# A change to a kernel

A Trainium2 kernel in Tile for eight cores. Each change is traced through the code before it is run; then its result is given, and at the end why.

## The inputs

From the reference program:

~~~python
D_MODEL = 1024
BATCH = 1
SEQ = 256
DEPTH = 1
CONV_DIM = D_MODEL
CONV_WIDTH = 31
GMLP_DIM = D_MODEL
GMLP_HEADS = 8
GMLP_HEAD_DIM = GMLP_DIM // GMLP_HEADS
CHUNK = 128
N_EXPERTS = 32
TOP_K = 4
D_EXPERT = D_MODEL
SWIGLU_ALPHA = 1.702
SWIGLU_LIMIT = 7.0
MOE_BLOCK = 256
LN_EPS = 1e-5
DEEPNORM_ALPHA = (2.0 * DEPTH) ** 0.25
DEEPNORM_BETA = (8.0 * DEPTH) ** -0.25
N_MOD = 6
IN_WIDTHS = (CONV_DIM, CONV_DIM, GMLP_DIM, GMLP_DIM, D_MODEL, D_MODEL)
IN_DIM = sum(IN_WIDTHS)
IN_SPLITS = tuple(int(s) for s in np.cumsum(IN_WIDTHS)[:-1])
kernel_name = "conformer_gmlp_moe_deepnorm_block"
_first_inputs = setup_float32
_narrow_inputs = setup_float32
~~~

The reference program's inputs, by name, type and shape, before any split over the cores:

~~~text
x: bfloat16 [1, 256, 1024]
c: bfloat16 [1, 1024]
w_ada: bfloat16 [1, 1024, 6144]
b_ada: bfloat16 [1, 6144]
w_in: bfloat16 [1, 1024, 6144]
b_in: bfloat16 [1, 6144]
conv_w: bfloat16 [1, 31, 1024]
conv_b: bfloat16 [1, 1024]
ln_a_g: bfloat16 [1, 1024]
ln_a_b: bfloat16 [1, 1024]
w_pa: bfloat16 [1, 1024, 1024]
b_pa: bfloat16 [1, 1024]
ln_v_g: bfloat16 [1, 1024]
ln_v_b: bfloat16 [1, 1024]
w_s: bfloat16 [1, 8, 128, 128]
b_s: bfloat16 [1, 8, 128]
w_pb: bfloat16 [1, 1024, 1024]
b_pb: bfloat16 [1, 1024]
w_out: bfloat16 [1, 1024, 1024]
b_out: bfloat16 [1, 1024]
post1_g: bfloat16 [1, 1024]
post1_b: bfloat16 [1, 1024]
w_router: bfloat16 [1, 1024, 32]
b_router: bfloat16 [1, 32]
w_up: bfloat16 [1, 32, 1024, 2048]
b_up: bfloat16 [1, 32, 2048]
w_down: bfloat16 [1, 32, 1024, 1024]
b_down: bfloat16 [1, 32, 1024]
post2_g: bfloat16 [1, 1024]
post2_b: bfloat16 [1, 1024]
~~~

## The kernel

This version passes the check below. Parts that the changes do not touch are left out, as marked.

~~~python
import numpy as np
import ml_dtypes
from concourse import bass, mybir
F32 = mybir.dt.float32
BF16 = mybir.dt.bfloat16
ACT = mybir.ActivationFunctionType
OP = mybir.AluOpType
AXX = mybir.AxisListType.X
EIGHT = ("core_a", "core_b", "hbm")
FOUR = ("core_a", "core_b")
ALPHA = 2.0 ** 0.25
EPS = 1e-5
LIMIT = 7.0
SW_ALPHA = 1.702
NE = 16
KT = 8
CW = 31
def input_shard_spec():
    return {
        "c": (None, EIGHT),
        "w_ada": (None, EIGHT, None),
        "conv_w": (None, None, EIGHT),
        "conv_b": (None, EIGHT),
        "ln_a_g": (None, EIGHT),
        "ln_a_b": (None, EIGHT),
        "ln_v_g": (None, EIGHT),
        "ln_v_b": (None, EIGHT),
        "w_s": (None, EIGHT, None, None),
        "b_s": (None, EIGHT, None),
        "w_pa": (None, EIGHT, None),
        "w_pb": (None, EIGHT, None),
        "w_up": (None, "hbm", None, None),
        "b_up": (None, "hbm", None),
        "w_down": (None, "hbm", FOUR, None),
        "b_down": (None, "hbm", None),
    }
def _tables():
    i = np.arange(128)
    ident = np.eye(128)
    sel = np.zeros((128, 2, 32))
    for b in range(2):
        for p in range(128):
            sel[p, b, 2 * (p % 16) + b] = 1.0
    mask = (i[:, None] <= i[None, :]).astype(np.float64)
    rsel = np.zeros((128, 2, 128))
    for h in range(2):
        for m in range(128):
            rsel[2 * (m // 32) + h, h, m] = 1.0
    bf = np.concatenate([ident, sel.reshape(128, 64), mask, rsel.reshape(128, 256)], axis=1)
    blk = (i[:, None] % 32 == i[None, :] % 32) / 1024.0
    f32 = blk
    return bf.astype(ml_dtypes.bfloat16), f32.astype(np.float32)
def kernel(tc, ins, outs):
    nc = tc.nc
    V, S, T, G = nc.vector, nc.scalar, nc.tensor, nc.gpsimd
    tb_np, tf_np = _tables()
    tab_b = nc.inline_tensor(tb_np, name="tab_b")
    tab_f = nc.inline_tensor(tf_np, name="tab_f")
    pid = nc.sync.partition_id()
    col = nc.sync.snap(pid * 128)
    qcol = nc.sync.snap((pid // 2) * 256)
    tok = nc.sync.snap(pid * 32)
    from contextlib import ExitStack
    with ExitStack() as top:
        per = top.enter_context(tc.sbuf_pool(name="per", bufs=1))
        w1 = top.enter_context(tc.sbuf_pool(name="w1", bufs=4))
        mix = ExitStack()
        mix.enter_context(
            tc.manual_schedule(
                engines={
                    mybir.EngineType.PE,
                    mybir.EngineType.Pool,
                    mybir.EngineType.DVE,
                    mybir.EngineType.Activation,
                }
            )
        )
        mx = mix.enter_context(tc.sbuf_pool(name="mx", bufs=1))
        wk4 = mix.enter_context(tc.sbuf_pool(name="wk4", bufs=4))
        wk = mix.enter_context(tc.sbuf_pool(name="wk", bufs=2))
        ps = mix.enter_context(tc.psum_pool(name="ps", bufs=7))
        def P(pool, shape, dt, name):
            return pool.tile(shape, dt, name=name)
        def bank(shape, dt, name):
            return ps.tile(shape, dt, name=name, tag="bank")
        cB = P(per, [128, 576], BF16, "cB")
        cF = P(per, [128, 128], F32, "cF")
        ident = cB[:, 0:128]
        mask = cB[:, 192:320]
        blk = cF[:, 0:128]
        def selb(b):
            return cB[:, 128 + 32 * b : 160 + 32 * b]
        e1 = P(mx, [128, 8, 16], F32, "e1")
        e1b = P(mx, [128, 8, 32], F32, "e1b")
        e2 = P(mx, [128, 8, 8], F32, "e2")
        eg = P(mx, [128, 2, 256], BF16, "eg")
        e3a = P(mx, [128, 2, 1024], BF16, "e3a")
        e3b = P(mx, [128, 2, 1024], BF16, "e3b")
        e5 = P(per, [128, 8, 256], BF16, "e5")
        e6 = P(per, [32, 8, 16], BF16, "e6")
        e7 = P(per, [128, 2, 1024], BF16, "e7")
        e8 = P(per, [128, 8, 256], BF16, "e8")
        recvs = [e1, e1b, e2, eg, e3a, e3b, e5, e6, e7, e8]
        cc = top.enter_context(
            tc.collective(replica_groups=[list(range(8))], shared_outs=[t[:] for t in recvs], sems=10)
        )
        sem_of = {id(t): cc.sems[i] for i, t in enumerate(recvs)}
        def send(dst, src, **kw):
            sem = sem_of[id(dst)]
            n = cc.remote_dma_broadcast_einops(dst[:], src, remote_sem=sem, **kw)
            cc.wait_inc(sem, n, acquire=[dst[:]])
        chain = []
        def bulk(out, in_, depth=3, after=None):
            h = nc.sync.dma_start(out=out, in_=in_)
            if after is not None:
                tc.add_manual_dep(
                    h.ins,
                    after.ins.name,
                    mybir.DependencyInfo(mybir.DependencyClass.Sync, mybir.DependencyReason.DATA),
                )
            elif len(chain) >= depth:
                tc.add_manual_dep(
                    h.ins,
                    chain[-depth].ins.name,
                    mybir.DependencyInfo(mybir.DependencyClass.Sync, mybir.DependencyReason.DATA),
                )
            chain.append(h)
        ccol = P(mx, [128, 1], BF16, "ccol")
        nc.sync.dma_start(out=ccol[:], in_=ins["c"][:, :].rearrange("o d -> d o"))
        wada = P(mx, [128, 6144], BF16, "wada")
        wada_d = ins["w_ada"][0]
        xt = P(mx, [128, 2, 1024], BF16, "xt")
        xd = ins["x"][0]
# ... lines 134 to 144 left out
        onesb = P(mx, [128, 128], BF16, "onesb")
        V.memset(onesb[:], 1.0)
        mhalf = P(per, [128, 8], F32, "mhalf")
# ... lines 148 to 154 left out
        warm = P(mx, [128, 8], F32, "warm")
# ... lines 156 to 158 left out
        wps = ps.tile([128, 512], F32, name="wps", tag="warm", bufs=1)
        def spin(n):
            for _ in range(n):
                T.matmul(wps[:], lhsT=rhsw[:, 0:128], rhs=rhsw[:], start=True, stop=True)
# ... lines 163 to 165 left out
        xve = P(mx, [128, 2], F32, "xve")
        def xstat(b):
            for h in range(2):
                V.bn_stats(xbs[:, b, h], xt[:, b, 512 * h : 512 * h + 512])
# ... lines 170 to 172 left out
        cs = P(mx, [128, 1], BF16, "cs")
# ... lines 174 to 217 left out
        cbrow = P(mx, [1, 128], BF16, "cbrow")
        nc.gpsimd.dma_start(out=cbrow[:], in_=ins["conv_b"][:, :])
        ws = P(mx, [128, 128], BF16, "ws")
        nc.gpsimd.dma_start(out=ws[:], in_=ins["w_s"][0, 0])
        bsrow = P(mx, [1, 128], BF16, "bsrow")
        nc.gpsimd.dma_start(out=bsrow[:], in_=ins["b_s"][0])
        pvec = P(mx, [8, 5, 128], BF16, "pvec")
        for i, n in enumerate(["b_out", "post1_g", "post1_b", "post2_g", "post2_b"]):
            nc.gpsimd.dma_start(out=pvec[:, i], in_=ins[n][0].rearrange("(a c) -> a c", a=8))
        wrt = P(mx, [128, KT, 32], BF16, "wrt")
        nc.gpsimd.dma_start(out=wrt[:], in_=ins["w_router"][0].rearrange("(k p) e -> p k e", p=128))
        brt = P(mx, [1, 32], BF16, "brt")
        nc.gpsimd.dma_start(out=brt[:], in_=ins["b_router"][:, :])
        bdn = P(per, [16, 1024], BF16, "bdn")
        nc.gpsimd.dma_start(out=bdn[:], in_=ins["b_down"][0])
        cT_ps = bank([128, 32], BF16, "cT_ps")
        T.transpose(cT_ps[:, 0:31], crows[:], ident[0:31, 0:31])
        cT = P(mx, [128, 32], F32, "cT")
        S.copy(cT[:, 0:31], cT_ps[:, 0:31])
        diag = P(mx, [128, CW, 128], BF16, "diag")
        for j in range(0, 6):
            S.activation(diag[:, j], ident, ACT.Copy, scale=cT[:, j : j + 1])
        aT_ps = bank([128, 64], BF16, "aT_ps")
        T.transpose(aT_ps[:], arows[:], ident[0:64, 0:64])
        aT = P(mx, [128, 64], F32, "aT")
        V.tensor_copy(aT[:], aT_ps[:])
# ... lines 244 to 274 left out
        for j in range(12, 24):
            V.tensor_scalar(diag[:, j], ident, cT[:, j : j + 1], None, OP.mult)
        def proj(s, name):
            o = bank([128, 256], F32, name)
            for i, k in enumerate((0, 2, 4, 6, 1, 3, 5, 7)):
                T.matmul(o[:], lhsT=win[:, s, k], rhs=hT[:, k], start=i == 0, stop=i == KT - 1)
            return o
        def tok_block(ap, b):
            return ap.rearrange("p (m w) -> p w m", w=2)[:, b]
        pg = proj(1, "pg")
        sg = wk4.tile([128, 256], F32, name="sg", tag="t")
# ... lines 286 to 298 left out
        ev = wk4.tile([128, 2, 128], F32, name="ev", tag="t")
        S.activation(ev[:], vp[:], ACT.Erf, scale=0.5 ** 0.5)
        vh2 = wk4.tile([128, 2, 128], F32, name="vh2", tag="t")
        V.tensor_scalar(vh2[:], vp[:], 0.5, None, OP.mult)
        zp = [bank([128, 128], F32, "zp%d" % b) for b in range(2)]
# ... lines 304 to 318 left out
        for b in range(2):
            junk = wk.tile([128, 128], F32, name="junk%d" % b, tag="junk")
            S.activation(junk[:], g2[:, b], ACT.Square, scale=1.0 / 32, accum_out=st[:, 6 + b : 7 + b])
        zc = P(mx, [128, 2, 128], F32, "zc")
        for b in range(2):
            V.tensor_scalar(zc[:, b], zp[b][:], 1.0 / 1024, 0.0, OP.mult, OP.add, accum_out=st[:, b : b + 1])
            junk = wk.tile([128, 128], F32, name="junkc%d" % b, tag="junk")
# ... lines 326 to 329 left out
        for b in range(2):
            for k in range(KT):
                T.matmul(gp[:, b], lhsT=tok_block(hT[:, k], b), rhs=win[:, 4:6, k], start=k == 0, stop=False)
            T.matmul(gp[:, b], lhsT=onesb[0:1, :], rhs=brow[:, 4:6], start=False, stop=True)
        ub = wk4.tile([128, 256], F32, name="ub", tag="t")
        V.tensor_scalar(ub[:], up[:], bin_[2], None, OP.add)
        eu = wk4.tile([128, 256], F32, name="eu", tag="t")
        S.activation(eu[:], ub[:], ACT.Erf, scale=0.5 ** 0.5)
        rT_ps = bank([128, 4], BF16, "rT_ps")
        T.transpose(rT_ps[:], rows[:], ident[0:4, 0:4])
        rT = P(mx, [128, 4], F32, "rT")
        S.copy(rT[:], rT_ps[:])
        lag, lab, lvg, lvb = [rT[:, i : i + 1] for i in range(4)]
        wc_ps = bank([128, 128], BF16, "wc_ps")
        T.transpose(wc_ps[:], ws[:], ident)
        mp2 = bank([128, 32], F32, "mp2")
        for i in range(32):
            T.matmul(mp2[:, i : i + 1], lhsT=wada[:, 2048 + 128 * i : 2176 + 128 * i], rhs=cs[:], start=True, stop=True)
        mpo2 = P(mx, [128, 32], F32, "mpo2")
        S.copy(mpo2[:], mp2[:])
        send(e1b, mpo2[:], repeat="R p f -> S p R f")
        sgo = P(mx, [128, 2, 256], BF16, "sgo")
        S.activation(sgo[:], gp[:], ACT.Sigmoid)
        tot = P(mx, [128, 8], F32, "tot")
        tot_i = V.tensor_reduce(tot[:], e2[:].rearrange("p r f -> p f r"), AXX, OP.add)
        for k in range(2, KT):
            bulk(wout[:, k], ins["w_out"][0][128 * k : 128 * k + 128, :], after=tot_i if k == 2 else None)
        bup = P(mx, [64, 128], BF16, "bup")
        for h in range(2):
            nc.sync.dma_start(
                out=bup[32 * h : 32 * h + 32, :],
                in_=ins["b_up"][0][:, bass.ds(h * 1024 + qcol, 256)].rearrange("e (h c) -> e h c", h=2),
            )
        tv = tot[:].rearrange("p (w q b) -> p w q b", w=2, q=2)
        m2 = P(mx, [128, 2, 2], F32, "m2")
        V.tensor_mul(m2[:], tv[:, :, 0], tv[:, :, 0])
        vr = P(mx, [128, 2, 2], F32, "vr")
        V.scalar_tensor_tensor(vr[:], tv[:, :, 1], EPS, m2[:], OP.add, OP.subtract)
        u2 = P(mx, [128, 256], F32, "u2")
        V.scalar_tensor_tensor(u2[:], eu[:], 1.0, ub[:], OP.add, OP.mult)
        wcT = P(mx, [128, 128], BF16, "wcT")
        V.tensor_mul(wcT[:], wc_ps[:], mask)
        rs_ps = bank([128, 128], F32, "rs_ps")
        T.matmul(rs_ps[:], lhsT=onesb[:], rhs=wcT[:], start=True, stop=True)
        bs_ps = bank([128, 128], F32, "bs_ps")
        T.matmul(bs_ps[:], lhsT=onesb[0:1, :], rhs=bsrow[:], start=True, stop=True)
        bs_sb = P(mx, [128, 128], F32, "bs_sb")
        S.activation(bs_sb[:], bs_ps[:], ACT.Copy, scale=0.5)
# ... lines 378 to 381 left out
        rstd = P(mx, [128, 2, 2], F32, "rstd")
        nmr = P(mx, [128, 2, 2], F32, "nmr")
# ... lines 384 to 390 left out
        V.scalar_tensor_tensor(nmr[:, 0], tv[:, 0, 0], -1.0, rstd[:, 0], OP.mult, OP.mult)
        def evac(i, dst, src):
            if i % 2:
                S.copy(dst, src)
            else:
                V.tensor_copy(dst, src)
        def reduce_cols(rcv, name):
            o = bank([128, KT, 32], F32, name)
            for k in range(KT):
                for b in range(2):
                    T.matmul(
                        o[:, k],
                        lhsT=rcv[:, b, 128 * k : 128 * k + 128],
                        rhs=selb(b),
                        start=b == 0,
                        stop=b == 1,
                    )
            return o
        zn = P(mx, [128, 2, 128], BF16, "zn")
        zt = [bank([128, 2, 128], BF16, "zt%d" % i) for i in range(2)]
        vh = P(mx, [128, 2, 128], BF16, "vh")
        V.tensor_scalar(zn[:, 0], zp[0][:], rstd[:, 0, 0:1], nmr[:, 0, 0:1], OP.mult, OP.add)
        S.activation(zn[:, 1], zp[1][:], ACT.Identity, bias=nmr[:, 0, 1:2], scale=rstd[:, 0, 1:2])
        for b in range(2):
            for i in range(2):
                T.transpose(zt[i][:, b], zn[:, b], ident)
        zs = wk4.tile([128, 256], F32, name="zs", tag="t")
        S.activation(zs[:], zt[0][:].rearrange("p b t -> p (b t)"), ACT.Sigmoid, bias=lab, scale=lag)
        V.scalar_tensor_tensor(nmr[:, 1], tv[:, 1, 0], -1.0, rstd[:, 1], OP.mult, OP.mult)
        zl_ = wk4.tile([128, 256], F32, name="zl_", tag="t")
        V.tensor_scalar(zl_[:], zt[1][:].rearrange("p b t -> p (b t)"), lag, lab, OP.mult, OP.add)
        sa = P(mx, [128, 256], BF16, "sa")
        V.tensor_mul(sa[:], zl_[:], zs[:])
        for b in range(2):
            S.activation(vh[:, b], g2[:, b], ACT.Identity, bias=nmr[:, 1, b : b + 1], scale=rstd[:, 1, b : b + 1])
        def partial_out(src, w, name, engs):
            yp = P(mx, [128, 2, 1024], BF16, name)
            outs_ = []
            for b in range(2):
                for n in range(2):
                    o = bank([128, 512], F32, name + "%d%d" % (b, n))
                    T.matmul(o[:], lhsT=tok_block(src, b), rhs=w[:, 512 * n : 512 * n + 512], start=True, stop=True)
                    outs_.append((engs[2 * b + n], yp[:, b, 512 * n : 512 * n + 512], o[:]))
            return yp, outs_
        ypa, evs = partial_out(sa[:], wpa, "ypa", (1, 1, 1, 0))
        mxp = bank([128, 2, 128], F32, "mxp")
        for b in range(2):
            T.matmul(mxp[:, b], lhsT=vh[:, b], rhs=wcT[:], start=True, stop=True)
        for e in evs[:3]:
            evac(*e)
        mt = wk4.tile([128, 2, 128], F32, name="mt", tag="t")
        V.tensor_mul(mt[:], mxp[:], ga_[:])
        gd = P(mx, [128, 256], BF16, "gd")
        V.tensor_add(gd[:].rearrange("p (b t) -> p b t", b=2), mt[:], gb_[:])
        evac(*evs[3])
        send(e3b, ypa[:], rearrange="R (S p) b f -> S (R p) b f")
        ypb, evs = partial_out(gd[:], wpb, "ypb", (1, 0, 1, 0))
        for e in evs:
            evac(*e)
        send(e3a, ypb[:], rearrange="R (S p) b f -> S (R p) b f")
        mods2 = P(mx, [128, 32], F32, "mods2")
        V.tensor_reduce(mods2[:], e1b[:].rearrange("p r f -> p f r"), AXX, OP.add)
        V.tensor_add(mods2[:], mods2[:], aT[:, 16:48])
        V.tensor_scalar(mods2[:, 16:24], mods2[:, 16:24], 1.0, None, OP.add)
# ... lines 455 to 468 left out
        for g in range(2):
# ... lines 470 to 478 left out
            sgT.append(t)
        def colb(c):
            return aT[:, c : c + 8].unsqueeze(2).broadcast_to([128, 8, 32])
        mc = P(mx, [128, KT, 32], F32, "mc")
# ... lines 483 to 504 left out
        ya = reduce_cols(e3b, "ya")
        t1 = P(mx, [128, KT, 32], F32, "t1")
        V.tensor_mul(t1[:], ya[:], sgT[0][:])
        V.tensor_add(t1[:], t1[:], mc[:])
        yb = reduce_cols(e3a, "yb")
        spin(4)
        t2 = P(mx, [128, KT, 32], F32, "t2")
        t2_i = V.tensor_mul(t2[:], yb[:], sgT[1][:])
        wud = ins["w_up"][0]
        wdd = ins["w_down"][0]
        def load_expert(pool, e, after=None):
            wu = pool.tile([128, KT, 512], BF16, name="wu%d" % e, tag="wu")
            wd = pool.tile([128, 2, 1024], BF16, name="wd%d" % e, tag="wd")
            src = wud[e].rearrange("(k p) c -> p k c", p=128)
            for h in range(2):
                for i in range(2):
                    bulk(
                        wu[:, 4 * i : 4 * i + 4, 256 * h : 256 * h + 256],
                        src[:, 4 * i : 4 * i + 4, bass.ds(h * 1024 + qcol, 256)],
                        after=after if h + i == 0 else None,
                    )
            for h in range(2):
                bulk(wd[:, h], wdd[e][128 * h : 128 * h + 128, :])
            return wu, wd
        wts = []
        gate_i = t2_i
        for e in range(2):
            wts.append(load_expert(w1, e, gate_i if e == 0 else None))
        mg = P(mx, [128, KT, 32], BF16, "mg")
        V.tensor_add(mg[:], t1[:], t2[:])
        yr = bank([128, 256], F32, "yr")
        for k in range(KT):
            for j in range(4):
                T.matmul(
# ... lines 539 to 541 left out
                    start=k == 0,
                    stop=k == KT - 1,
                )
        def reduce_tokens(dst, rcv):
            for j in range(4):
                for b in range(2):
                    T.matmul(
                        dst[32 * j : 32 * j + 32, :],
                        lhsT=selb(b),
                        rhs=rcv[:, b, 256 * j : 256 * j + 256],
                        start=b == 0,
                        stop=b == 1,
                    )
        def ln_stats(pool, pspool, src, acc, name, tag=None):
            sq = wk4.tile([128, 256], F32, name=name + "sq", tag="t") if pool is mx else P(pool, [128, 256], F32, name + "sq")
            o = pspool.tile([128, 3], F32, name=name + "ps", tag=tag)
            T.matmul(o[:], lhsT=epsf[0:1, 0:128], rhs=epsf[0:1, 128:131], start=True, stop=False)
            S.activation(sq[:], src, ACT.Square, accum_out=acc[:, 1:2])
            V.tensor_scalar(acc[:, 2:3], acc[:, 0:1], -1.0, None, OP.mult)
            T.matmul(o[:], lhsT=blk, rhs=acc[:], start=False, stop=True)
            m = P(pool, [128, 1], F32, name + "m")
            V.tensor_scalar(m[:], o[:, 0:1], o[:, 2:3], o[:, 1:2], OP.mult, OP.add)
            r = P(pool, [128, 1], F32, name + "r")
            G.tensor_tensor(r[:], m[:], mhalf[:, 0:1], OP.pow)
            return o[:, 0:1], r[:]
# ... lines 567 to 570 left out
        mu, rs = ln_stats(mx, ps, r1[:], a1, "l1", "bank")
# ... lines 572 to 575 left out
        V.scalar_tensor_tensor(x1[:], r1g[:], rs, p1b, OP.mult, OP.add, accum_out=a2[:, 0:1])
        mu, rs = ln_stats(mx, ps, x1[:], a2, "l2", "bank")
        hh = wk4.tile([128, 256], F32, name="hh", tag="t")
        V.scalar_tensor_tensor(hh[:], x1[:], mu, scale2, OP.subtract, OP.mult)
        h2 = P(mx, [128, 256], BF16, "h2")
        V.scalar_tensor_tensor(h2[:], hh[:], rs, shift2, OP.mult, OP.add)
        h2p = bank([128, 2, 128], BF16, "h2p")
        for h in range(2):
            T.transpose(h2p[:, h], h2[:, 128 * h : 128 * h + 128], ident)
        h2o = P(mx, [128, 256], BF16, "h2o")
        V.tensor_copy(
            h2o[:].rearrange("p (j h t) -> p h j t", j=4, h=2), h2p[:].rearrange("p h (j t) -> p h j t", j=4)
        )
        send(e5, h2o[:], repeat="R p f -> S p R f")
        bT_ps = bank([128, 64], BF16, "bT_ps")
        T.transpose(bT_ps[:], bup[:], ident[0:64, 0:64])
        bupT = P(per, [128, 64], F32, "bupT")
        V.tensor_copy(bupT[:], bT_ps[:])
        lgp = bank([32, 32], F32, "lgp")
        for k in range(KT):
            T.matmul(lgp[:], lhsT=h2o[:, 32 * k : 32 * k + 32], rhs=wrt[:, k], start=k == 0, stop=False)
        T.matmul(lgp[:], lhsT=onesb[0:1, 0:32], rhs=brt[:], start=False, stop=True)
        lg = P(mx, [32, 32], F32, "lg")
        V.tensor_copy(lg[:], lgp[:])
        m8 = P(mx, [32, 8], F32, "m8")
        V.max(m8[:], lg[:])
        nm = P(mx, [32, 1], F32, "nm")
        V.tensor_scalar(nm[:], m8[:, 0:1], -1.0, None, OP.mult)
        ex = P(mx, [32, 32], F32, "ex")
        S.activation(ex[:], lg[:], ACT.Exp, bias=nm[:])
        exm = P(mx, [32, 32], F32, "exm")
        sm = P(mx, [32, 2], F32, "sm")
        V.scalar_tensor_tensor(exm[:], lg[:], m8[:, 3:4], ex[:], OP.is_ge, OP.mult, accum_out=sm[:, 0:1])
        V.reciprocal(sm[:, 1:2], sm[:, 0:1])
        gt = P(mx, [32, 4, 32], BF16, "gt")
        V.tensor_scalar(
            gt[:], exm[:].unsqueeze(1).broadcast_to([32, 4, 32]), sm[:, 1:2], None, OP.mult
        )
        send(e6, gt[:].rearrange("p a (b e) -> p (a b) e", b=2), rearrange="R t S e -> S t R e")
        gtp = bank([16, 256], BF16, "gtp")
        for r in range(8):
            T.transpose(gtp[:, 32 * r : 32 * r + 32], e6[:, r], ident[0:32, 0:32])
        gT = P(per, [16, 256], BF16, "gT")
        V.tensor_copy(gT[:], gtp[:])
        gall = P(per, [128, NE, 256], BF16, "gall")
        for e in range(0, NE, 2):
            o = bank([128, 2, 256], F32, "go%d" % e)
            for i in range(2):
                T.matmul(
                    o[:, i],
                    lhsT=ident[0:16, e + i : e + i + 1].broadcast_to([16, 128]),
                    rhs=gT[:],
                    start=True,
                    stop=True,
                )
            evac(e // 2, gall[:, e : e + 2], o[:])
        mix.close()
        w2 = top.enter_context(tc.sbuf_pool(name="w2", bufs=4, reuse_waits="tile"))
        yps = top.enter_context(tc.psum_pool(name="yps", bufs=1, reuse_waits="tile"))
        zps = top.enter_context(tc.psum_pool(name="zps", bufs=2, reuse_waits="tile"))
        ek = top.enter_context(tc.sbuf_pool(name="ek", bufs=2, reuse_waits="tile"))
        wts += [load_expert(w1 if e < 4 else w2, e) for e in range(2, 8)]
        ya_ps = [[yps.tile([128, 512], F32, name="y%d%d" % (b, n)) for n in range(2)] for b in range(2)]
        bdq = P(per, [16, 1024], BF16, "bdq")
        G.tensor_scalar(bdq[:], bdn[:], 0.25, None, OP.mult)
        for b in range(2):
            for n in range(2):
                T.matmul(
                    ya_ps[b][n][:],
                    lhsT=tok_block(gT[:], b),
                    rhs=bdq[:, 512 * n : 512 * n + 512],
                    start=True,
                    stop=False,
                    skip_group_check=True,
                )
        for e in range(NE):
            if e >= 8:
                wts.append(load_expert(w1 if e % 8 < 4 else w2, e))
            wu, wd = wts[e]
            zg = zps.tile([128, 2, 256], F32, name="zg%d" % e, tag="zg")
            zl = zps.tile([128, 2, 256], F32, name="zl%d" % e, tag="zl")
            for half, z in ((0, zg), (1, zl)):
                for hb in range(2):
                    for k in range(KT):
                        T.matmul(
                            z[:, hb],
                            lhsT=wu[:, k, 256 * half + 128 * hb : 256 * half + 128 * hb + 128],
                            rhs=e5[:, :, 32 * k : 32 * k + 32],
                            start=k == 0,
                            stop=k == KT - 1,
                        )
            g = ek.tile([128, 2, 256], BF16, name="g%d" % e, tag="g")
            l = ek.tile([128, 2, 256], BF16, name="l%d" % e, tag="l")
            for hb in range(2):
                V.tensor_scalar(g[:, hb], zg[:, hb], bupT[:, 2 * e + hb : 2 * e + hb + 1], LIMIT, OP.add, OP.min)
                S.activation(l[:, hb], zl[:, hb], ACT.Identity, bias=bupT[:, 32 + 2 * e + hb : 33 + 2 * e + hb])
            sgm = ek.tile([128, 2, 256], BF16, name="sgm%d" % e, tag="sgm")
            S.activation(sgm[:], g[:], ACT.Sigmoid, scale=SW_ALPHA)
            V.tensor_scalar(l[:], l[:], -LIMIT, LIMIT, OP.max, OP.min)
            V.tensor_mul(g[:], g[:], sgm[:])
            V.scalar_tensor_tensor(g[:], l[:], 1.0, g[:], OP.add, OP.mult)
            a = ek.tile([128, 2, 256], BF16, name="a%d" % e, tag="a")
            V.tensor_mul(a[:], g[:], gall[:, e].unsqueeze(1).broadcast_to([128, 2, 256]))
            for b in range(2):
                for n in range(2):
                    for hb in range(2):
                        T.matmul(
                            ya_ps[b][n][:],
                            lhsT=tok_block(a[:, hb], b),
                            rhs=wd[:, hb, 512 * n : 512 * n + 512],
                            start=False,
                            stop=e == NE - 1 and hb == 1,
                            skip_group_check=True,
                        )
        yo = P(ek, [128, 2, 1024], BF16, "yo")
        for b in range(2):
            for n in range(2):
                evac(n, yo[:, b, 512 * n : 512 * n + 512], ya_ps[b][n][:])
        send(e7, yo[:], rearrange="R (S p) b f -> S (R p) b f")
        G.tensor_scalar(x1[:], x1[:], ALPHA, None, OP.mult)
        fr = zps.tile([128, 256], F32, name="fr", tag="zg")
        reduce_tokens(fr, e7)
        r2 = P(ek, [128, 256], F32, "r2")
        a3 = P(ek, [128, 3], F32, "a3")
        V.tensor_mul(r2[:], fr[:], gate2)
        V.scalar_tensor_tensor(r2[:], r2[:], 1.0, x1[:], OP.mult, OP.add, accum_out=a3[:, 0:1])
        mu, rs = ln_stats(ek, zps, r2[:], a3, "l3", "zl")
        r2g = P(ek, [128, 256], F32, "r2g")
        V.scalar_tensor_tensor(r2g[:], r2[:], mu, p2g, OP.subtract, OP.mult)
        ob = P(ek, [128, 256], BF16, "ob")
        V.scalar_tensor_tensor(ob[:], r2g[:], rs, p2b, OP.mult, OP.add)
        send(e8, ob[:], repeat="R p f -> S p R f")
        od = outs[0][0].rearrange("(r t) f -> t r f", t=32)
        for j in range(4):
            eng = nc.sync if j % 2 else nc.scalar
            eng.dma_start(out=od[:, :, 256 * j : 256 * j + 256], in_=e8[32 * j : 32 * j + 32])
~~~

## The check

Each version is built for the chip and then run in the instruction-level simulator with its race detector on. The run must end, and the outputs must be finite and agree with the reference within bounds. A version can fail by a data race, a semaphore race, a deadlock, NaN or inf, wrong values, a read of memory that it has not written, or a refusal by the build. The simulator fills memory that was never written with NaN and refuses most reads of bytes that still belong to an earlier tile. Tile gives a tile its slot at its first write; tiles of one tag take their slots in the order in which the code first writes them, while other ready work may be reordered; a deadlock over slots is found when the kernel is built. The race detector takes semaphore waits and drains, with what follows from them, as order. Queue order serves between TensorE's matmuls and transposes, except in the row-tile case below; on another engine it does not order a compute instruction's write after an earlier compute instruction's read, whatever the distance. It also counts as data races, when nothing orders them, two engines on one PSUM bank and 32-partition quadrant, reads included; two matmuls from different row tiles of one tiling mode into one bank and quadrant; and two Pool instructions in which different Q7 cores both read or both write the same 16 partitions, the cores being counted from each operand's start partition. A wait on an engine's compute instruction covers its earlier compute instructions. Most reads of SBUF or PSUM bytes last written under another tensor's name are refused, padding included.

## Change 1, to the kernel above

~~~diff
--- before.py
+++ after.py
@@ -12,7 +12,10 @@
 EPS = 1e-5
 LIMIT = 7.0
 SW_ALPHA = 1.702
-NE = 16
+NPF = 2
+NDY = 15
+NBUF = 11
+NS = NPF + NDY
 KT = 8
 CW = 31
 def input_shard_spec():
@@ -29,10 +32,7 @@
         "b_s": (None, EIGHT, None),
         "w_pa": (None, EIGHT, None),
         "w_pb": (None, EIGHT, None),
-        "w_up": (None, "hbm", None, None),
-        "b_up": (None, "hbm", None),
-        "w_down": (None, "hbm", FOUR, None),
-        "b_down": (None, "hbm", None),
+        "w_down": (None, None, FOUR, None),
     }
 def _tables():
     i = np.arange(128)
@@ -49,21 +49,39 @@
     bf = np.concatenate([ident, sel.reshape(128, 64), mask, rsel.reshape(128, 256)], axis=1)
     blk = (i[:, None] % 32 == i[None, :] % 32) / 1024.0
     f32 = blk
-    return bf.astype(ml_dtypes.bfloat16), f32.astype(np.float32)
+    e = np.arange(32)
+    par = np.zeros((2, 32, 100))
+    free = (e >= 2 * NPF).astype(np.float64)
+    for p in range(2):
+        before = (e[:, None] < e[None, :]) if p == 0 else (e[:, None] > e[None, :])
+        tri = free[:, None] * before
+        wgt = np.where(e >= 2 * NPF, 1.0, np.where(e // NPF == p, -1.0, 1.0))
+        par[p, :, 0:32] = 2 * tri - wgt[:, None]
+        par[p, :, 32:64] = tri
+        for i in range(NPF):
+            par[p, p * NPF + i, 64 + i] = 1.0
+        par[p, :, 72:72 + NDY] = np.arange(NDY)[None, :]
+        par[p, :, 96] = e
+        par[p, :, 97] = free
+        par[p, :, 98] = p - 2
+    return bf.astype(ml_dtypes.bfloat16), f32.astype(np.float32), par.astype(ml_dtypes.bfloat16)
 def kernel(tc, ins, outs):
     nc = tc.nc
     V, S, T, G = nc.vector, nc.scalar, nc.tensor, nc.gpsimd
-    tb_np, tf_np = _tables()
+    tb_np, tf_np, tp_np = _tables()
     tab_b = nc.inline_tensor(tb_np, name="tab_b")
     tab_f = nc.inline_tensor(tf_np, name="tab_f")
+    tab_p = nc.inline_tensor(tp_np, name="tab_p")
     pid = nc.sync.partition_id()
     col = nc.sync.snap(pid * 128)
     qcol = nc.sync.snap((pid // 2) * 256)
     tok = nc.sync.snap(pid * 32)
+    par = nc.sync.snap(pid % 2)
+    pre0 = nc.sync.snap((pid % 2) * NPF)
     from contextlib import ExitStack
     with ExitStack() as top:
         per = top.enter_context(tc.sbuf_pool(name="per", bufs=1))
-        w1 = top.enter_context(tc.sbuf_pool(name="w1", bufs=4))
+        w1 = top.enter_context(tc.sbuf_pool(name="w1", bufs=NPF))
         mix = ExitStack()
         mix.enter_context(
             tc.manual_schedule(
@@ -97,7 +115,7 @@
         e3a = P(mx, [128, 2, 1024], BF16, "e3a")
         e3b = P(mx, [128, 2, 1024], BF16, "e3b")
         e5 = P(per, [128, 8, 256], BF16, "e5")
-        e6 = P(per, [32, 8, 16], BF16, "e6")
+        e6 = P(per, [32, 8, 32], BF16, "e6")
         e7 = P(per, [128, 2, 1024], BF16, "e7")
         e8 = P(per, [128, 8, 256], BF16, "e8")
         recvs = [e1, e1b, e2, eg, e3a, e3b, e5, e6, e7, e8]
@@ -228,7 +246,7 @@
         nc.gpsimd.dma_start(out=wrt[:], in_=ins["w_router"][0].rearrange("(k p) e -> p k e", p=128))
         brt = P(mx, [1, 32], BF16, "brt")
         nc.gpsimd.dma_start(out=brt[:], in_=ins["b_router"][:, :])
-        bdn = P(per, [16, 1024], BF16, "bdn")
+        bdn = P(mx, [32, 1024], BF16, "bdn")
         nc.gpsimd.dma_start(out=bdn[:], in_=ins["b_down"][0])
         cT_ps = bank([128, 32], BF16, "cT_ps")
         T.transpose(cT_ps[:, 0:31], crows[:], ident[0:31, 0:31])
@@ -342,24 +360,17 @@
         lag, lab, lvg, lvb = [rT[:, i : i + 1] for i in range(4)]
         wc_ps = bank([128, 128], BF16, "wc_ps")
         T.transpose(wc_ps[:], ws[:], ident)
-        mp2 = bank([128, 32], F32, "mp2")
-        for i in range(32):
-            T.matmul(mp2[:, i : i + 1], lhsT=wada[:, 2048 + 128 * i : 2176 + 128 * i], rhs=cs[:], start=True, stop=True)
-        mpo2 = P(mx, [128, 32], F32, "mpo2")
-        S.copy(mpo2[:], mp2[:])
-        send(e1b, mpo2[:], repeat="R p f -> S p R f")
         sgo = P(mx, [128, 2, 256], BF16, "sgo")
         S.activation(sgo[:], gp[:], ACT.Sigmoid)
         tot = P(mx, [128, 8], F32, "tot")
         tot_i = V.tensor_reduce(tot[:], e2[:].rearrange("p r f -> p f r"), AXX, OP.add)
         for k in range(2, KT):
             bulk(wout[:, k], ins["w_out"][0][128 * k : 128 * k + 128, :], after=tot_i if k == 2 else None)
-        bup = P(mx, [64, 128], BF16, "bup")
+        bup = P(mx, [32, 2, 256], BF16, "bup")
         for h in range(2):
-            nc.sync.dma_start(
-                out=bup[32 * h : 32 * h + 32, :],
-                in_=ins["b_up"][0][:, bass.ds(h * 1024 + qcol, 256)].rearrange("e (h c) -> e h c", h=2),
-            )
+            nc.sync.dma_start(out=bup[:, h], in_=ins["b_up"][0][:, bass.ds(h * 1024 + qcol, 256)])
+        tpar = P(mx, [32, 100], BF16, "tpar")
+        nc.sync.dma_start(out=tpar[:], in_=tab_p[bass.ds(par, 1)].rearrange("o e c -> (o e) c"))
         tv = tot[:].rearrange("p (w q b) -> p w q b", w=2, q=2)
         m2 = P(mx, [128, 2, 2], F32, "m2")
         V.tensor_mul(m2[:], tv[:, :, 0], tv[:, :, 0])
@@ -409,8 +420,8 @@
         zn = P(mx, [128, 2, 128], BF16, "zn")
         zt = [bank([128, 2, 128], BF16, "zt%d" % i) for i in range(2)]
         vh = P(mx, [128, 2, 128], BF16, "vh")
-        V.tensor_scalar(zn[:, 0], zp[0][:], rstd[:, 0, 0:1], nmr[:, 0, 0:1], OP.mult, OP.add)
-        S.activation(zn[:, 1], zp[1][:], ACT.Identity, bias=nmr[:, 0, 1:2], scale=rstd[:, 0, 1:2])
+        for b in range(2):
+            V.tensor_scalar(zn[:, b], zp[b][:], rstd[:, 0, b : b + 1], nmr[:, 0, b : b + 1], OP.mult, OP.add)
         for b in range(2):
             for i in range(2):
                 T.transpose(zt[i][:, b], zn[:, b], ident)
@@ -423,6 +434,12 @@
         V.tensor_mul(sa[:], zl_[:], zs[:])
         for b in range(2):
             S.activation(vh[:, b], g2[:, b], ACT.Identity, bias=nmr[:, 1, b : b + 1], scale=rstd[:, 1, b : b + 1])
+        mp2 = bank([128, 32], F32, "mp2")
+        for i in range(32):
+            T.matmul(mp2[:, i : i + 1], lhsT=wada[:, 2048 + 128 * i : 2176 + 128 * i], rhs=cs[:], start=True, stop=True)
+        mpo2 = P(mx, [128, 32], F32, "mpo2")
+        S.copy(mpo2[:], mp2[:])
+        send(e1b, mpo2[:], repeat="R p f -> S p R f")
         def partial_out(src, w, name, engs):
             yp = P(mx, [128, 2, 1024], BF16, name)
             outs_ = []
@@ -432,10 +449,10 @@
                     T.matmul(o[:], lhsT=tok_block(src, b), rhs=w[:, 512 * n : 512 * n + 512], start=True, stop=True)
                     outs_.append((engs[2 * b + n], yp[:, b, 512 * n : 512 * n + 512], o[:]))
             return yp, outs_
+        mxp = bank([128, 2, 128], F32, "mxp")
+        for b in range(2):
+            T.matmul(mxp[:, b], lhsT=vh[:, b], rhs=wcT[:], start=True, stop=True)
         ypa, evs = partial_out(sa[:], wpa, "ypa", (1, 1, 1, 0))
-        mxp = bank([128, 2, 128], F32, "mxp")
-        for b in range(2):
-            T.matmul(mxp[:, b], lhsT=vh[:, b], rhs=wcT[:], start=True, stop=True)
         for e in evs[:3]:
             evac(*e)
         mt = wk4.tile([128, 2, 128], F32, name="mt", tag="t")
@@ -512,24 +529,24 @@
         t2_i = V.tensor_mul(t2[:], yb[:], sgT[1][:])
         wud = ins["w_up"][0]
         wdd = ins["w_down"][0]
-        def load_expert(pool, e, after=None):
-            wu = pool.tile([128, KT, 512], BF16, name="wu%d" % e, tag="wu")
-            wd = pool.tile([128, 2, 1024], BF16, name="wd%d" % e, tag="wd")
-            src = wud[e].rearrange("(k p) c -> p k c", p=128)
+        def load_static(i, after=None):
+            wu = w1.tile([128, KT, 512], BF16, name="wu%d" % i, tag="wu")
+            wd = w1.tile([128, 2, 1024], BF16, name="wd%d" % i, tag="wd")
+            src = wud[bass.ds(pre0 + i, 1)].rearrange("o (k p) c -> p (o k) c", p=128)
             for h in range(2):
-                for i in range(2):
+                for n in range(2):
                     bulk(
-                        wu[:, 4 * i : 4 * i + 4, 256 * h : 256 * h + 256],
-                        src[:, 4 * i : 4 * i + 4, bass.ds(h * 1024 + qcol, 256)],
-                        after=after if h + i == 0 else None,
+                        wu[:, 4 * n : 4 * n + 4, 256 * h : 256 * h + 256],
+                        src[:, 4 * n : 4 * n + 4, bass.ds(h * 1024 + qcol, 256)],
+                        after=after if h + n == 0 else None,
                     )
             for h in range(2):
-                bulk(wd[:, h], wdd[e][128 * h : 128 * h + 128, :])
+                bulk(wd[:, h], wdd[bass.ds(pre0 + i, 1), 128 * h : 128 * h + 128, :].rearrange("o p c -> (o p) c"))
             return wu, wd
         wts = []
         gate_i = t2_i
-        for e in range(2):
-            wts.append(load_expert(w1, e, gate_i if e == 0 else None))
+        for i in range(NPF):
+            wts.append(load_static(i, gate_i if i == 0 else None))
         mg = P(mx, [128, KT, 32], BF16, "mg")
         V.tensor_add(mg[:], t1[:], t2[:])
         yr = bank([128, 256], F32, "yr")
@@ -587,10 +604,6 @@
             h2o[:].rearrange("p (j h t) -> p h j t", j=4, h=2), h2p[:].rearrange("p h (j t) -> p h j t", j=4)
         )
         send(e5, h2o[:], repeat="R p f -> S p R f")
-        bT_ps = bank([128, 64], BF16, "bT_ps")
-        T.transpose(bT_ps[:], bup[:], ident[0:64, 0:64])
-        bupT = P(per, [128, 64], F32, "bupT")
-        V.tensor_copy(bupT[:], bT_ps[:])
         lgp = bank([32, 32], F32, "lgp")
         for k in range(KT):
             T.matmul(lgp[:], lhsT=h2o[:, 32 * k : 32 * k + 32], rhs=wrt[:, k], start=k == 0, stop=False)
@@ -607,99 +620,151 @@
         sm = P(mx, [32, 2], F32, "sm")
         V.scalar_tensor_tensor(exm[:], lg[:], m8[:, 3:4], ex[:], OP.is_ge, OP.mult, accum_out=sm[:, 0:1])
         V.reciprocal(sm[:, 1:2], sm[:, 0:1])
-        gt = P(mx, [32, 4, 32], BF16, "gt")
-        V.tensor_scalar(
-            gt[:], exm[:].unsqueeze(1).broadcast_to([32, 4, 32]), sm[:, 1:2], None, OP.mult
-        )
-        send(e6, gt[:].rearrange("p a (b e) -> p (a b) e", b=2), rearrange="R t S e -> S t R e")
-        gtp = bank([16, 256], BF16, "gtp")
+        gt = P(mx, [32, 32], BF16, "gt")
+        V.tensor_scalar(gt[:], exm[:], sm[:, 1:2], None, OP.mult)
+        send(e6, gt[:], repeat="R t e -> S t R e")
+        tpf = P(mx, [32, 100], F32, "tpf")
+        S.copy(tpf[:], tpar[:])
+        bq = P(per, [32, 1024], BF16, "bq")
+        S.activation(bq[:], bdn[:], ACT.Copy, scale=0.125)
+        sel = P(per, [32, NS], BF16, "sel")
+        V.tensor_copy(sel[:, 0:NPF], tpar[:, 64 : 64 + NPF])
+        S.activation(warm[:], mhalf[:], ACT.Sigmoid)
+        gtp = bank([32, 256], BF16, "gtp")
         for r in range(8):
             T.transpose(gtp[:, 32 * r : 32 * r + 32], e6[:, r], ident[0:32, 0:32])
-        gT = P(per, [16, 256], BF16, "gT")
+        amax = P(mx, [32, 1], F32, "amax")
+        V.tensor_reduce(amax[:], gtp[:], AXX, OP.max)
+        ab = P(mx, [32, 1], BF16, "ab")
+        V.tensor_scalar(ab[:], amax[:], 0.0, None, OP.is_gt)
+        gT = P(per, [32, 256], BF16, "gT")
         V.tensor_copy(gT[:], gtp[:])
-        gall = P(per, [128, NE, 256], BF16, "gall")
-        for e in range(0, NE, 2):
-            o = bank([128, 2, 256], F32, "go%d" % e)
-            for i in range(2):
-                T.matmul(
-                    o[:, i],
-                    lhsT=ident[0:16, e + i : e + i + 1].broadcast_to([16, 128]),
-                    rhs=gT[:],
-                    start=True,
-                    stop=True,
-                )
-            evac(e // 2, gall[:, e : e + 2], o[:])
+        anf = P(mx, [32, 2], F32, "anf")
+        V.tensor_mul(anf[:, 0:1], ab[:], tpf[:, 97:98])
+        qr = bank([32, 2], F32, "qr")
+        T.matmul(qr[:, 0:1], lhsT=tpar[:, 0:32], rhs=ab[:], start=True, stop=True)
+        T.matmul(qr[:, 1:2], lhsT=tpar[:, 32:64], rhs=ab[:], start=True, stop=True)
+        V.tensor_scalar(anf[:, 1:2], qr[:, 0:1], tpf[:, 98:99], anf[:, 0:1], OP.is_le, OP.mult)
+        V.tensor_scalar(sel[:, NPF:NS], tpf[:, 72 : 72 + NDY], qr[:, 1:2], anf[:, 1:2], OP.is_equal, OP.mult)
+        vb = P(mx, [32, 1], BF16, "vb")
+        V.tensor_copy(vb[:], anf[:, 1:2])
+        rowp = bank([1, 64], F32, "rowp")
+        T.matmul(rowp[:, 0:NS], lhsT=tpar[:, 96:97], rhs=sel[:], start=True, stop=True)
+        T.matmul(rowp[:, 32 : 32 + NPF], lhsT=ab[:], rhs=sel[:, 0:NPF], start=True, stop=True)
+        T.matmul(rowp[:, 48:49], lhsT=vb[:], rhs=onesb[0:32, 0:1], start=True, stop=True)
+        rowi = P(per, [1, 64], mybir.dt.int32, "rowi")
+        V.tensor_copy(rowi[:, 0:NS], rowp[:, 0:NS])
+        V.tensor_copy(rowi[:, 32 : 32 + NPF], rowp[:, 32 : 32 + NPF])
+        V.tensor_copy(rowi[:, 48:49], rowp[:, 48:49])
+        bsp = bank([128, 4, NS], F32, "bsp")
+        for c in range(4):
+            T.matmul(bsp[:, c], lhsT=bup[:, c // 2, 128 * (c % 2) : 128 * (c % 2) + 128], rhs=sel[:], start=True, stop=True)
+        bsl = P(per, [128, 4, NS], F32, "bsl")
+        S.copy(bsl[:, 0:2], bsp[:, 0:2])
+        S.activation(bsl[:, 2:4], bsp[:, 2:4], ACT.Copy, bias=1.0)
+        ET = mybir.EngineType
+        comp = [ET.PE, ET.Activation, ET.DVE]
+        flags = [
+            nc.values_load(rowi[0:1, 32 + i : 33 + i], engines=comp, min_val=0, max_val=1, skip_runtime_bounds_check_because="the sum of a one-hot column times a 0/1 flag")
+            for i in range(NPF)
+        ]
+        ndyn = nc.values_load(rowi[0:1, 48:49], engines=comp + [ET.SP], min_val=0, max_val=NDY, skip_runtime_bounds_check_because="at most 15 experts are left for a half after balancing")
         mix.close()
-        w2 = top.enter_context(tc.sbuf_pool(name="w2", bufs=4, reuse_waits="tile"))
+        w2 = top.enter_context(tc.sbuf_pool(name="w2", bufs=NBUF, reuse_waits="tile"))
         yps = top.enter_context(tc.psum_pool(name="yps", bufs=1, reuse_waits="tile"))
-        zps = top.enter_context(tc.psum_pool(name="zps", bufs=2, reuse_waits="tile"))
+        zps = top.enter_context(tc.psum_pool(name="zps", bufs=4, reuse_waits="tile"))
         ek = top.enter_context(tc.sbuf_pool(name="ek", bufs=2, reuse_waits="tile"))
-        wts += [load_expert(w1 if e < 4 else w2, e) for e in range(2, 8)]
+        def dyn_tiles(i):
+            return (
+                w2.tile([128, KT, 512], BF16, name="xu%d" % i, tag="wu"),
+                w2.tile([128, 2, 1024], BF16, name="xd%d" % i, tag="wd"),
+            )
+        def dyn_load(i, wu, wd):
+            e = nc.values_load(rowi[0:1, NPF + i : NPF + i + 1], engines=[ET.SP], min_val=0, max_val=31, skip_runtime_bounds_check_because="an expert index times a one-hot column")
+            src = wud[bass.ds(e, 1)].rearrange("o (k p) c -> p (o k) c", p=128)
+            for h in range(2):
+                nc.sync.dma_start(out=wu[:, :, 256 * h : 256 * h + 256], in_=src[:, :, bass.ds(h * 1024 + qcol, 256)])
+            nc.sync.dma_start(out=wd[:], in_=wdd[bass.ds(e, 1)].rearrange("o (h p) c -> p (o h) c", p=128))
+        dyn = [dyn_tiles(i) for i in range(NBUF)]
+        with ExitStack() as st_:
+            for i in range(NBUF):
+                st_.enter_context(tc.If(ndyn > i))
+                dyn_load(i, *dyn[i])
         ya_ps = [[yps.tile([128, 512], F32, name="y%d%d" % (b, n)) for n in range(2)] for b in range(2)]
-        bdq = P(per, [16, 1024], BF16, "bdq")
-        G.tensor_scalar(bdq[:], bdn[:], 0.25, None, OP.mult)
         for b in range(2):
             for n in range(2):
                 T.matmul(
                     ya_ps[b][n][:],
                     lhsT=tok_block(gT[:], b),
-                    rhs=bdq[:, 512 * n : 512 * n + 512],
+                    rhs=bq[:, 512 * n : 512 * n + 512],
                     start=True,
                     stop=False,
                     skip_group_check=True,
                 )
-        for e in range(NE):
-            if e >= 8:
-                wts.append(load_expert(w1 if e % 8 < 4 else w2, e))
-            wu, wd = wts[e]
-            zg = zps.tile([128, 2, 256], F32, name="zg%d" % e, tag="zg")
-            zl = zps.tile([128, 2, 256], F32, name="zl%d" % e, tag="zl")
-            for half, z in ((0, zg), (1, zl)):
-                for hb in range(2):
+        def expert(slot, wu, wd):
+            gs = zps.tile([128, 256], F32, name="gs%d" % slot, tag="z")
+            T.matmul(gs[:], lhsT=sel[:, slot : slot + 1].broadcast_to([32, 128]), rhs=gT[:], start=True, stop=True)
+            gb = ek.tile([128, 256], BF16, name="gb%d" % slot, tag="gb")
+            S.copy(gb[:], gs[:])
+            acts = []
+            for hb in range(2):
+                z = []
+                for half in range(2):
+                    t = zps.tile([128, 256], F32, name="z%d_%d%d" % (slot, hb, half), tag="z")
                     for k in range(KT):
                         T.matmul(
-                            z[:, hb],
+                            t[:],
                             lhsT=wu[:, k, 256 * half + 128 * hb : 256 * half + 128 * hb + 128],
                             rhs=e5[:, :, 32 * k : 32 * k + 32],
                             start=k == 0,
                             stop=k == KT - 1,
                         )
-            g = ek.tile([128, 2, 256], BF16, name="g%d" % e, tag="g")
-            l = ek.tile([128, 2, 256], BF16, name="l%d" % e, tag="l")
+                    z.append(t)
+                def ek_tile(n):
+                    return ek.tile([128, 256], BF16, name="%s%d_%d" % (n, slot, hb), tag=n)
+                g, l, sg_, w_, a_ = [ek_tile(n) for n in ("g", "l", "sg", "w", "a")]
+                V.tensor_scalar(g[:], z[0][:], bsl[:, hb, slot : slot + 1], LIMIT, OP.add, OP.min)
+                S.activation(sg_[:], g[:], ACT.Sigmoid, scale=SW_ALPHA)
+                V.tensor_mul(w_[:], g[:], gb[:])
+                S.activation(l[:], z[1][:], ACT.Identity, bias=bsl[:, 2 + hb, slot : slot + 1])
+                V.tensor_mul(w_[:], w_[:], sg_[:])
+                V.tensor_scalar(l[:], l[:], 1.0 - LIMIT, 1.0 + LIMIT, OP.max, OP.min)
+                V.tensor_mul(a_[:], w_[:], l[:])
+                acts.append(a_)
             for hb in range(2):
-                V.tensor_scalar(g[:, hb], zg[:, hb], bupT[:, 2 * e + hb : 2 * e + hb + 1], LIMIT, OP.add, OP.min)
-                S.activation(l[:, hb], zl[:, hb], ACT.Identity, bias=bupT[:, 32 + 2 * e + hb : 33 + 2 * e + hb])
-            sgm = ek.tile([128, 2, 256], BF16, name="sgm%d" % e, tag="sgm")
-            S.activation(sgm[:], g[:], ACT.Sigmoid, scale=SW_ALPHA)
-            V.tensor_scalar(l[:], l[:], -LIMIT, LIMIT, OP.max, OP.min)
-            V.tensor_mul(g[:], g[:], sgm[:])
-            V.scalar_tensor_tensor(g[:], l[:], 1.0, g[:], OP.add, OP.mult)
-            a = ek.tile([128, 2, 256], BF16, name="a%d" % e, tag="a")
-            V.tensor_mul(a[:], g[:], gall[:, e].unsqueeze(1).broadcast_to([128, 2, 256]))
-            for b in range(2):
-                for n in range(2):
-                    for hb in range(2):
+                for b in range(2):
+                    for n in range(2):
                         T.matmul(
                             ya_ps[b][n][:],
-                            lhsT=tok_block(a[:, hb], b),
+                            lhsT=tok_block(acts[hb][:], b),
                             rhs=wd[:, hb, 512 * n : 512 * n + 512],
                             start=False,
-                            stop=e == NE - 1 and hb == 1,
+                            stop=False,
                             skip_group_check=True,
                         )
+        for i in range(NPF):
+            with tc.If(flags[i] > 0):
+                expert(i, *wts[i])
+        with ExitStack() as st_:
+            for i in range(NDY):
+                st_.enter_context(tc.If(ndyn > i))
+                if i >= NBUF:
+                    dyn.append(dyn_tiles(i))
+                    dyn_load(i, *dyn[i])
+                expert(NPF + i, *dyn[i])
         yo = P(ek, [128, 2, 1024], BF16, "yo")
         for b in range(2):
             for n in range(2):
                 evac(n, yo[:, b, 512 * n : 512 * n + 512], ya_ps[b][n][:])
         send(e7, yo[:], rearrange="R (S p) b f -> S (R p) b f")
         G.tensor_scalar(x1[:], x1[:], ALPHA, None, OP.mult)
-        fr = zps.tile([128, 256], F32, name="fr", tag="zg")
+        fr = zps.tile([128, 256], F32, name="fr", tag="z")
         reduce_tokens(fr, e7)
         r2 = P(ek, [128, 256], F32, "r2")
         a3 = P(ek, [128, 3], F32, "a3")
         V.tensor_mul(r2[:], fr[:], gate2)
         V.scalar_tensor_tensor(r2[:], r2[:], 1.0, x1[:], OP.mult, OP.add, accum_out=a3[:, 0:1])
-        mu, rs = ln_stats(ek, zps, r2[:], a3, "l3", "zl")
+        mu, rs = ln_stats(ek, zps, r2[:], a3, "l3", "z")
         r2g = P(ek, [128, 256], F32, "r2g")
         V.scalar_tensor_tensor(r2g[:], r2[:], mu, p2g, OP.subtract, OP.mult)
         ob = P(ek, [128, 256], BF16, "ob")
~~~

### Trace

1. The hunks, in order.
 - Constants: `NE` becomes `NPF = 2`, `NDY = 15`, `NBUF = 11`, `NS = 17`.
 - Shard spec: `w_up`, `b_up`, `b_down` unsharded; `w_down` split by `FOUR` only.
 - `_tables`: a third table (2, 32, 100).
 - Registers `par`, `pre0`; `w1` falls to 2 slots; `e6` is [32, 8, 32].
 - `bdn` moves to `mx` with 32 rows; `bup` is [32, 2, 256]; `tpar` is new.
 - `mp2` and the `e1b` send move later; `zn[:, 1]` moves to VectorE; `mxp` moves before `ypa`.
 - `load_static` replaces `load_expert`; `bupT` and `gall` go.
 - Routing makes `sel`, `rowi`, `bsl` and registers.
 - `w2` gets 11 slots; `zps` has one tag `z` with 4; the expert loop runs inside `tc.If`.

2. Shapes and offsets. `EIGHT` ends in "hbm", and `qcol` uses `pid // 2`, so `pid % 2` is the half. With 32 experts on every core, `wud` is [32, 1024, 2048] and `wdd` is [32, 256, 1024]. `pre0 + i` reaches at most 2 + 1 = 3; `e` is at most 31. `src` is [128, 8, 2048], cut at `h * 1024 + qcol` for 256 columns, at most 1024 + 768 + 256 = 2048. All stay in bounds.

3. Does the balancing split every active free expert exactly once? Let F be the active free experts, s0 and s1 the active prefix counts, d = s1 - s0. Half 0 takes rank B when `2B - (F - s0 + s1) <= -2`, so n0 = floor((F + d)/2). Half 1 counts from the top with `<= -1`, so n1 = floor((F - d + 1)/2).
 - F = 28, d = 0: 14 and 14.
 - F = 28, d = 2: 15 and 13; d = -2: 13 and 15. The largest is 15 = `NDY`.
 - F = 7, d = 0: 3 and 4.
 - F = 1, d = -2: n0 is negative, so none; n1's limit 2 covers the one.
 F + d and F - d share parity, so the limits sum to F; no expert is lost or doubled. All values are small integers, exact in bf16. Both halves read the same broadcast gates, so they agree.

4. Does `sel` index correctly? `qr[:, 1:2]` is the rank; `sel[:, 2:17]` is (j == rank) × taken. `rowp[:, 0:17]` = expert index per slot, `[:, 32:34]` the prefix flags, `[:, 48:49]` the sum of `vb`. The start flags of these matmuls clear bits, not data (the Trainium skill's PSUM page), and none accumulates, so columns in one bank survive. The three `rowi` copies write exactly the columns that `values_load` reads: 32, 33, 48, and 2 to 16. `qr[:, 1:2]` as a PSUM pointer scalar does not count as a second PSUM tensor, and both pointer scalars are fp32. Legal.

5. Written before read? `tpf` is written by `S.copy` from `tpar`, which its DMA fills whole. `sel[:, 0:2]` and `sel[:, 2:17]` are both written before the `rowp` and `bsp` matmuls. `bq` comes from `bdn[32, 1024]`, filled from the unsharded `b_down`. `mhalf`, `onesb`, `warm` and `bdn` are read before `mix.close()`; later code uses `gT`, `bq`, `sel`, `rowi`, `bsl`, all in `per`.

6. Arithmetic. The bias matmul now contracts 32 experts on all 8 cores with 0.125: 8 × 0.125 = 1 (before: four cores per half × 0.25). `bsl` for c = 2, 3 carries +1, and `l` is clipped to [-6, 8], which equals clip(l, ±7) + 1. Column c = 2·half + hb matches `256 * half + 128 * hb` of `wu`. The product g · gate · sigmoid · (l + 1) is as before. Values hold.

7. Moves in the mixer. Would `mp2` after the `vh` activations take a bank still held? At `mxp` and `ypa` the live banks are `mxp` and four `ypa`, plus `mp2` until `S.copy`: at most six of seven. `zp`, `gp`, `wc_ps`, `rs_ps`, `bs_ps` have printed or earlier readers before that, except the readers of `rs_ps` in left-out lines 378 to 381, which still precede. `mods2` still reads `e1b` after the send. With `mp2` gone from before `zt`, one fewer bank is asked for while `zp` is live. `zn[:, 1]` on VectorE reads one PSUM tensor with two fp32 scalars.

8. PSUM in the expert phase: `yps` 4 banks and `z` 4 banks, 8 in all. One expert asks for `gs`, z00, z01, z10, z11: the fifth takes the bank of `gs`, freed by `S.copy(gb)`, which needs no later matmul. `fr` and the `l3` statistics take tag `z` afterwards. `a` has two slots and both `acts` live until the second matmuls; the next expert's first `a` waits for them, and TensorE's next up-projections do not depend on it. No cycle.

9. Does the missing `stop=True` matter? Every accumulating matmul has `stop=False`. The PSUM page says the last flag has no observable effect and that a synchronised mid-group read is allowed; `skip_group_check=True` stands on each. The opening matmul with `start=True` is unconditional, so with no expert the banks still hold written values.

10. SBUF after `mix.close()`. `w1` 2 × 12288 = 24576 bytes, `w2` 11 × 12288 = 135168. Printed `per` tiles: about 17.7 KB. `ek`: 6144 for the six tags, `yo` 8192, `r2`, `r2g`, `l3sq` 2048 each, `ob` 1024, small ones: about 21.7 KB. That is about 199100 bytes of about 208 KiB; the tiles of `per` in left-out lines (such as those of `x1` and `gate2`) come on top. The exact total cannot be formed, but about 13.5 KiB is left for them.

11. The conditionals. Flags are loaded on PE, Activation and DVE; `expert` uses only `T`, `S`, `V`. `ndyn` is loaded on SP also, and the load nest uses only `nc.sync`. For i = 0, the load sits under `ndyn > 0` and the read under the same test. For i = 10 likewise. For i = 11, `dyn_load` under `ndyn > 11` takes slot 0, whose reader `expert(2)` ran in the enclosing block. For i = 14 slot 3, read by `expert(5)`. Reads never outrun writes. No send lies inside an `If`, so cores with different counts still meet at `e7`.

12. Is a wait lost when a block is skipped? `e5`'s `wait_inc` is issued with the send, outside any `If`. The first `ek` and `zps` writes over old mixer memory may lie in a skipped block; the waits for the next writer are generated, and no printed line removes them.

13. Weighing: no fault followed from the printed lines. The riskiest new access is the load into a reused `w2` slot at i >= 11 inside nested conditions; it is closed by `expert(NPF + i, *dyn[i])` in the enclosing blocks, whose reads the slot reuse waits for. Residual risk lies in semaphore handling over skipped blocks and in the space sum. The forecast is a pass.

Verdict before the run: it passes the check (chance of passing: 72 in 100).

### Result

The version deadlocked.

~~~text
concourse.bass_interp.DeadlockException: Deadlock detected!
Tile xu11_2057 (needed by I-1326, BassTileConditionalBlock from kernel.py::748) is waiting for a slot of tag 'wu' of pool 'w2' (bufs=11); all of that tag's slots are held by xu0_1000, xu10_1020, xu1_1002, xu2_1004, xu3_1006, xu4_1008, xu5_1010, xu6_1012, xu7_1014, xu8_1016, xu9_1018.
If the tiles on a line above must be live at the same time, raise bufs= for their tag or give some of them another tag.
Core 0 deadlocked waiting for tile slot xu11_2057 (space=SB, bytes=1048576, tag=Some("wu_w2_989")) in instruction I-1326
~~~

## Trying a fix

The message says that `xu11` asks for a slot of tag `wu` in `w2` while `xu0` to `xu10` hold all 11, and names a conditional block, I-1326, as the one that needs it. Those eleven tiles are made by `dyn_tiles` outside any `If`, written in the load nest and read in the separate expert nest. A block is scheduled as one unit, so a tile written outside it and read inside it can be released only after the whole outermost expert block. The line `dyn.append(dyn_tiles(i))` asks for a new slot inside that very block at i = 11: the block waits for releases that come after itself. Step 11 missed this by counting only the inner read of `expert(2)`. The `xd` tiles share the slip. A repair can reload old buffers without a new slot. Rewriting the tiles of `dyn[i - NBUF]` does so, for both tags, and keeps `NBUF = 11` and the prefetch.

~~~diff
--- before.py
+++ after.py
@@ -750,5 +750,5 @@
                 st_.enter_context(tc.If(ndyn > i))
                 if i >= NBUF:
-                    dyn.append(dyn_tiles(i))
+                    dyn.append(dyn[i - NBUF])
                     dyn_load(i, *dyn[i])
                 expert(NPF + i, *dyn[i])
~~~

No slot of `w2` is asked for inside the expert nest now. For i = 11 to 14 the loads overwrite the tiles of `dyn[0]` to `dyn[3]`, whose matmul reads stand earlier in enclosing blocks, so ordinary tile dependencies order write after read and the next read after the write. No space is added. The tiles of `ek` and `zps` begin and end within one level and were not named. Remaining risks are the SBUF total and a fault in the conditionals that the deadlock hid. Chance of passing: 66 in 100.

The patched version passed the check.

The run confirms that `xu11` no longer has to wait for a slot, and it reports no fault in rewriting `dyn[0]` to `dyn[3]` where those reloads are executed; it does not show which block I-1326 is, and the patched version was not run on a chip. For the check, the patch cures the fault. It gives up no part of the change: `NBUF = 11` and the early loads stay, and each reload still waits for the buffer's earlier readers. No other printed place needs mending.

## Why change 1 failed

The deciding rule is Tile's on `If`: everything inside is scheduled as one discrete unit, and the outermost block here encloses all later trips. A slot goes back to its pool only after the last accessor of the tile that holds it. A tile that comes in from outside the block and is read inside it therefore keeps its slot until the block is done. Before the change the expert loop had no `tc.If`, so slots were released between experts.

On a chip. The build stops while the instructions are being ordered, so no program exists and nothing reaches a chip.

The trace in hindsight. Step 11 went wrong: "For i = 11, `dyn_load` under `ndyn > 11` takes slot 0, whose reader `expert(2)` ran in the enclosing block." It checked the run-time order of writes after reads, and assumed that a slot held by a tile written before a conditional block can be released midway through that block. Counting the slots of tag `wu` that are held when the block is reached and still read inside it, 11 of 11, against the four new tiles asked for inside, exposes it. Step 13 named this very access as the riskiest and closed it by the same argument.

Step 8 recycles `z` and `ek` slots inside the blocks without asking the same question. Those tags pass, and their tiles in `expert` are made and last used inside one block.

Step 7 counted six live banks without `zt`, and rightly: every `ypa` matmul reads `sa`, which is made from `zs` and `zl_`, the printed readers of `zt`. The patched version keeps that code.

Step 12 treats the `wait_inc` of `e5` as a wait at its place in the code. It only declares the count and executes nothing there; the readers of `e5`, the up-projection matmuls inside the conditional blocks, wait for it, and the end of the kernel waits for every announced count.

Steps 4 and 5 have harmless slips. The `rowi` copies also write columns 0 and 1, which no printed `values_load` reads; the printed new line writes `warm` rather than reading it; and `mhalf`, which is in `per`, is read again for `l3`.

To carry over. When a loop is moved into `tc.If` blocks, nested or not, check each tag whose slots are all held by tiles written before the outermost block and used inside it: a new tile of that tag inside the block waits for a release that can come only after the block.
